# A change to a kernel

A Trainium2 kernel in Tile. Each change is traced through the code before it is run; then its result is given, and at the end why.

## The inputs

From the reference program:

~~~python
D_MODEL = 1024
BATCH = 1
SEQ = 1024
DEPTH = 1
DEC_BATCH = 1
DEC_SEQ = 256
PAST_LEN = 128
GRID_W = 64
GDN_HEADS = 4
GDN_DK = 128
GDN_DV = 128
CONV_K = 5
CHUNK = 64
ATT_HEADS = 4
ATT_KV_HEADS = 2
ATT_HD = 128
ATT_GROUP = ATT_HEADS // ATT_KV_HEADS
Q_BLOCK = 128
ROPE_THETA = 10000.0
D_FF = 4 * D_MODEL
EPS = 1e-6
GDN_QK = GDN_HEADS * GDN_DK
GDN_VW = GDN_HEADS * GDN_DV
GDN_CONV_W = 2 * GDN_QK + GDN_VW
ATT_Q = ATT_HEADS * ATT_HD
ATT_KV = ATT_KV_HEADS * ATT_HD
MIX_WIDTH = GDN_VW + ATT_Q
IN_SIZES = (GDN_CONV_W, GDN_VW, GDN_HEADS, GDN_HEADS, GDN_HEADS, GDN_HEADS, ATT_Q, ATT_KV, ATT_KV)
IN_WIDTH = sum(IN_SIZES)
kernel_name = "hybrid_bidir_gdn_axial_gqa_encoder"
_drawn_inputs = setup_inputs
def setup_inputs(seed: int = 0) -> dict:
    key = jax.random.key(seed)
    ks = jax.random.split(key, 20)
    f32 = jnp.float32
    def gain(k, shape):
        return 1.0 + 0.1 * jax.random.normal(k, shape, f32)
    dt = jnp.exp(jax.random.uniform(ks[6], (DEPTH, 2, GDN_HEADS), f32, math.log(0.001), math.log(0.1)))
    dt_bias = dt + jnp.log(-jnp.expm1(-dt))
    A_log = jnp.log(jax.random.uniform(ks[7], (DEPTH, 2, GDN_HEADS), f32, 1.0, 16.0))
    return {
        "x_prompt": jax.random.normal(ks[0], (BATCH, SEQ, D_MODEL), f32),
        "x_sample": jax.random.normal(ks[1], (DEC_BATCH, DEC_SEQ, D_MODEL), f32),
        "norm_mix_pre": gain(ks[2], (DEPTH, D_MODEL)),
        "w_in": jax.random.normal(ks[3], (DEPTH, D_MODEL, IN_WIDTH), f32) * D_MODEL ** -0.5,
        "conv_w": jax.random.normal(ks[4], (DEPTH, CONV_K, GDN_CONV_W), f32) * CONV_K ** -0.5,
        "A_log_f": A_log[:, 0],
        "A_log_b": A_log[:, 1],
        "dt_bias_f": dt_bias[:, 0],
        "dt_bias_b": dt_bias[:, 1],
        "gdn_norm_w": gain(ks[8], (DEPTH, GDN_DV)),
        "q_norm_w": gain(ks[9], (DEPTH, ATT_HD)),
        "k_norm_w": gain(ks[10], (DEPTH, ATT_HD)),
        "w_out": jax.random.normal(ks[11], (DEPTH, MIX_WIDTH, D_MODEL), f32) * MIX_WIDTH ** -0.5,
        "norm_mix_post": gain(ks[12], (DEPTH, D_MODEL)),
        "norm_mlp_pre": gain(ks[13], (DEPTH, D_MODEL)),
        "w_up": jax.random.normal(ks[14], (DEPTH, D_MODEL, D_FF), f32) * D_MODEL ** -0.5,
        "w_down": jax.random.normal(ks[15], (DEPTH, D_FF, D_MODEL), f32) * D_FF ** -0.5,
        "norm_mlp_post": gain(ks[16], (DEPTH, D_MODEL)),
    }
def setup_inputs(seed=0):
    import zlib
    import numpy as np
    out = dict(_drawn_inputs(seed))
    spreads = {}
    factors = {'q_norm_w': 3.855, 'k_norm_w': 3.766}
    for name, (base, spread) in spreads.items():
        noise = np.random.default_rng([zlib.crc32(name.encode()), seed]).standard_normal(out[name].shape)
        drawn = base * np.exp(spread * noise) if base else spread * noise
        out[name] = __import__('jax').numpy.asarray(drawn.astype(out[name].dtype))
    for name, factor in factors.items():
        out[name] = (out[name] * factor).astype(out[name].dtype)
    return out
~~~

## The kernel

This version passes the check below. Parts that the changes do not touch are left out, as marked.

~~~python
import math
from contextlib import ExitStack
import numpy as np
import concourse.bass as bass
import concourse.tile as tile
from concourse import mybir
F32 = mybir.dt.float32
F32R = mybir.dt.float32r
BF16 = mybir.dt.bfloat16
I32 = mybir.dt.int32
AF = mybir.ActivationFunctionType
ALU = mybir.AluOpType
AX = mybir.AxisListType
PSUM = bass.MemoryType.PSUM
DRAM = bass.MemoryType.DRAM
DM = 1024
NT = 10
TOK = 1280
NPR = 8
H = 4
KD = 8
FF = 4096
EPS = 1e-6
MAGIC = float(0x5F3759DF)
SEQS = ((0, 8), (8, 2))
Q = 2
LA = 15
VP = 2
NPB = 2
WI = 11
UT = 8
ORDER = (
    "K0 K0 K0 K0 E0 E0 E0 E0 K1 E0 K1 S0 K1 K1 L0 E1 E1 V0 V0 E1 E1 L0 E1 K2 K2 K2 K2 E2 E2 E2 V1 E2 E2 "
    "V1 S1 K3 S2 K3 K3 L1 L1 V2 K3 L2 V2 V3 V3 E3 L2 a0 a0 E3 E3 a4 E3 E3 a4 S3 L3 a5 L3 a5 a6 a6 a1 a1 "
    "a2 a2 a3 a3 a7 a7"
)
def consts():
    idx = np.arange(128)
    ident = np.eye(128, dtype=np.float32)
    lt = (idx[:, None] < idx[None, :]).astype(np.float32)
    le = (idx[:, None] <= idx[None, :]).astype(np.float32)
    cst = np.concatenate([ident, lt, lt.T, le, le.T], axis=1)
    t = np.arange(1024)
    inv = 10000.0 ** (-np.arange(32, dtype=np.float64) / 32)
    row = inv[:, None] * (t // 64)[None, :]
    col = inv[:, None] * (t % 64)[None, :]
    cos = np.concatenate([np.cos(row)] * 2 + [np.cos(col)] * 2)
    sin = np.concatenate([-np.sin(row), np.sin(row), -np.sin(col), np.sin(col)])
    rope = np.stack([cos, sin], axis=1).astype(np.float32)
    return np.ascontiguousarray(cst), np.ascontiguousarray(rope)
def build(ctx, tc, I, O):
    nc = tc.nc
    V, S, G, T, SP = nc.vector, nc.scalar, nc.gpsimd, nc.tensor, nc.sync
    def pool(name, bufs=1, side=None, space=None):
        kw = {}
        if side:
            kw["side"] = side
        if space is not None:
            kw["space"] = space
        return tc.tile_pool(name=name, bufs=bufs, **kw)
    def f32(ap):
        return ap.bitcast(F32)
    def split(hi, lo, src, heng=None, leng=None):
        (S.copy if heng is None else heng)(hi, src)
        (V if leng is None else leng).tensor_tensor(lo, src, f32(hi), ALU.subtract)
    def rsqrt(p, out, ss, n, inv_n, tag, x_out=None):
        x = x_out if x_out is not None else p.tile([128, n], F32, tag=f"{tag}x", name=f"{tag}x")
        xh = p.tile([128, n], F32, tag=f"{tag}h", name=f"{tag}h")
        y = p.tile([128, n], F32, tag=f"{tag}y", name=f"{tag}y")
        t = p.tile([128, n], F32, tag=f"{tag}t", name=f"{tag}t")
# ... lines 71 to 74 left out
        for i in range(3):
            if n == 1:
                V.scalar_tensor_tensor(t, y, xh, y, ALU.mult, ALU.mult)
            else:
                V.tensor_tensor(t, y, y, ALU.mult)
                V.tensor_tensor(t, t, xh, ALU.mult)
            V.scalar_tensor_tensor(out if i == 2 else y, t, 1.5, y, ALU.add, ALU.mult)
    const = ctx.enter_context(pool("const"))
    gcs = ExitStack()
    gc = gcs.enter_context(pool("gc", side="right"))
    ps = ctx.enter_context(pool("ps", space=PSUM))
    pst = ExitStack()
    ps2 = [pst.enter_context(pool("ps2", space=PSUM))]
    dr = ctx.enter_context(pool("dr", space=DRAM))
    eps = const.tile([128, 1], F32, name="eps")
    G.memset(eps, EPS)
    z_d = dr.tile([TOK, 512], F32, name="z_d")
    aqkv_d = [dr.tile([128, TOK], F32, name=f"aqkv{j}_d") for j in range(6)]
    arot_d = [dr.tile([128, TOK], F32, name=f"arot{j}_d") for j in range(8)]
    scale = 128.0 ** -0.5
    og_d = dr.tile([TOK, 512], F32, name="og_d")
    vis_d = [dr.tile([128, NT, 9, 128], F32, name=f"vis{h}_d") for h in range(H)]
    oT_d = dr.tile([128, NT, 4, 128], F32, name="oT_d")
    x1_d = dr.tile([TOK, DM], F32, name="x1_d")
    def mm_tile(name="mm"):
        return ps.tile([128, 512], F32, tag="mm", name=name, bufs=3)
    def b_tile(tag, bufs, own=None):
        def get(name=None):
            return (own or ps2[0]).tile([128, 512], F32, tag=tag, name=name or tag, bufs=bufs)
        return get
    tr_tile = b_tile("tr", 2, ps)
    tq_tile = b_tile("tq", 1)
    iv_tile = b_tile("iv", 1)
    at_tile = b_tile("at", 1)
    ch_tile = b_tile("ch", 2)
    po_tile = b_tile("po", 1)
    pd_tile = b_tile("pd", 3)
    def x_rows(t):
        return I["x_prompt"][t * 128:(t + 1) * 128] if t < NPR else I["x_sample"][(t - NPR) * 128:(t - NPR + 1) * 128]
    def y_rows(t):
        return O["y_prompt"][t * 128:(t + 1) * 128] if t < NPR else O["y_sample"][(t - NPR) * 128:(t - NPR + 1) * 128]
    tstack = ExitStack()
    tp_ = tstack.enter_context(pool("tp"))
    hstack = ExitStack()
    hp = hstack.enter_context(pool("hp"))
    h_hi = hp.tile([128, KD, TOK], F32R, name="h_hi")
    h_lo = hp.tile([128, KD, TOK], F32R, name="h_lo")
    gates = gc.tile([128, NT, 16], F32, name="gates")
# ... lines 123 to 126 left out
    def x_load(t):
        x = xs.tile([128, DM], F32, tag="x", name="x", bufs=3)
        SP.dma_start(out=x, in_=x_rows(t))
        return x
    x = x_load(0)
    ident = const.tile([128, 128], F32, name="ident")
    SP.dma_start(out=ident, in_=I["c_cst"][:, 0:128])
    wpre = xs.tile([128, DM], F32, name="wpre")
    SP.dma_start(out=wpre, in_=I["norm_mix_pre"].partition_broadcast(128))
    def to_T(p, xn, d_hi, d_lo, t):
        for g in range(2):
            tp = tr_tile("xt")
            for k in range(4):
                T.transpose(tp[:, k * 128:(k + 1) * 128], xn[:, (g * 4 + k) * 128:(g * 4 + k + 1) * 128], ident)
            src = tp.rearrange("p (k c) -> p k c", k=4)
            hi = d_hi[:, g * 4:g * 4 + 4, t * 128:(t + 1) * 128]
            lo = d_lo[:, g * 4:g * 4 + 4, t * 128:(t + 1) * 128]
            split(hi, lo, src)
    def x_proc(t, x):
        junk = xs.tile([128, DM], F32, tag="junk", name="junk", bufs=1)
        ss = xs.tile([128, 1], F32, tag="ss", name="ss", bufs=3)
        S.activation(junk, x, AF.Square, accum_out=ss)
        rs = xs.tile([128, 1], F32, tag="rs", name="rs", bufs=3)
        rsqrt(xs, rs, ss, 1, 1.0 / DM, "n0")
        xn = xs.tile([128, DM], F32, tag="xn", name="xn", bufs=2)
        V.scalar_tensor_tensor(xn, x, rs, wpre, ALU.mult, ALU.mult)
        to_T(xs, xn, h_hi, h_lo, t)
    w_in = I["w_in"]
    def load_block(segs):
        wts = []
        for k in range(KD):
            raw = xp.tile([128, 512], F32, tag="wraw", name="wraw", bufs=4)
# ... lines 159 to 162 left out
            whi = xp.tile([128, 512], F32R, tag="whi", name="whi", bufs=8)
            wlo = xp.tile([128, 512], F32R, tag="wlo", name="wlo", bufs=8)
# ... lines 165 to 167 left out
    def nat_mm(t, wts):
        tk = slice(t * 128, (t + 1) * 128)
        pm = mm_tile("pn")
        for k in range(KD):
            whi, wlo = wts[k]
            T.matmul(pm, lhsT=h_hi[:, k, tk], rhs=whi, start=(k == 0), stop=False)
            T.matmul(pm, lhsT=h_hi[:, k, tk], rhs=wlo, start=False, stop=False)
            T.matmul(pm, lhsT=h_lo[:, k, tk], rhs=whi, start=False, stop=(k == KD - 1))
        return pm
    def nat_z(t, wts):
        tk = slice(t * 128, (t + 1) * 128)
        pm = nat_mm(t, wts)
        th = xp.tile([128, 512], F32, tag="th", name="th", bufs=2)
        S.activation(th, pm, AF.Tanh, scale=0.5)
        zs = xp.tile([128, 4, 128], F32, tag="zs", name="zs", bufs=2)
        V.scalar_tensor_tensor(zs.rearrange("p a b -> p (a b)"), th, 1.0, pm, ALU.add, ALU.mult)
        G.tensor_tensor(zs, zs, gw[:, None, :].to_broadcast([128, 4, 128]), ALU.mult)
        SP.dma_start(out=z_d[tk], in_=zs.rearrange("p a b -> p (a b)"))
    x_proc(0, x)
    wz = load_block([(1536, 512)])
    gw = gc.tile([128, 128], F32, name="gw")
    SP.dma_start(out=gw, in_=I["gdn_norm_w"].partition_broadcast(128))
# ... lines 190 to 194 left out
    incl = gc.tile([128, 2, 128], F32, name="incl")
    SP.dma_start(out=incl, in_=I["c_cst"][:, 384:640].rearrange("p (a b) -> p a b", a=2))
    m_le, m_ge = incl[:, 0], incl[:, 1]
    strict = gc.tile([128, 2, 128], F32R, name="strict")
    G.dma_start(out=strict, in_=I["c_cst"][:, 128:384].rearrange("p (a b) -> p a b", a=2))
    r_lt, r_gt = strict[:, 0], strict[:, 1]
    m_lt, m_gt = f32(r_lt), f32(r_gt)
    identr = gc.tile([128, 128], F32R, name="identr")
    V.tensor_copy(identr, ident)
    nmask = gc.tile([128, 2, 128], F32R, name="nmask")
    V.tensor_scalar(nmask, f32(strict), -1e30, None, ALU.mult)
    ones1 = gc.tile([128, 1], F32, name="ones1")
    G.memset(ones1, 1.0)
    ssa = gc.tile([128, 6, NT], F32, name="ssa")
    rsa = const.tile([128, 6, NT], F32, name="rsa")
    nsa = const.tile([128, 4, NT], F32, name="nsa")
    nw = gc.tile([128, 2, 2], F32, name="nw")
    rows = xp.tile([60, 128], F32, name="rows")
    SP.dma_start(out=rows, in_=I["conv_w"].rearrange("k (c p) -> (k c) p", p=128))
    nrow = xp.tile([2, 2, 128], F32, name="nrow")
    for i, nm in enumerate(("q_norm_w", "k_norm_w")):
        SP.dma_start(out=nrow[i:i + 1, 0], in_=I[nm][None, :])
# ... lines 217 to 224 left out
    cw = gc.tile([128, 5, 12], F32, name="cw")
    V.tensor_scalar(cw.rearrange("p k c -> p (k c)"), pw[:, 0:60], 0.5, None, ALU.mult)
    gw_raw = xp.tile([128, KD, 16], F32, name="gw_raw")
    SP.dma_start(out=gw_raw, in_=w_in[:, 2048:2064].rearrange("(k p) c -> p k c", p=128))
    gw2 = xp.tile([128, KD, 32], F32R, name="gw2")
    split(gw2[:, :, 0:16], gw2[:, :, 16:32], gw_raw)
    for t0, n in ((0, 512), (512, 512), (1024, 256)):
# ... lines 232 to 236 left out
        gT = xp.tile([32, 512], F32, tag="gT", name="gT", bufs=2)
# ... lines 238 to 242 left out
        pv = pt[:, :m * 32].rearrange("p (j c) -> p j c", j=m)
        tmp = xp.tile([128, 4, 16], F32, tag="gtmp", name="gtmp", bufs=2)
# ... lines 245 to 251 left out
    ab = gt.tile([128, 2, 8], F32, name="ab")
    for i, nm in enumerate(("A_log_f", "A_log_b", "dt_bias_f", "dt_bias_b")):
        SP.dma_start(out=ab[:, i // 2, (i % 2) * 4:(i % 2) * 4 + 4], in_=I[nm].partition_broadcast(128))
    na = gt.tile([128, 8], F32, name="na")
    S.activation(na, ab[:, 0], AF.Exp)
    V.tensor_scalar(na, na, -1.0, None, ALU.mult)
    NG = NT * 8
    beta = gc.tile([128, NT, 8], F32, name="beta")
    gg = gt.tile([128, NT, 8], F32, name="gg")
    gtmp = gt.tile([128, 4, NT, 8], F32, name="gtmp2")
# ... lines 262 to 281 left out
    gr = gc.tile([128, 2, NT, 8], F32R, name="gr")
    split(gr[:, 0], gr[:, 1], gg)
    ones = gt.tile([128, 128], F32, name="ones")
    G.memset(ones, 1.0)
    cum = gc.tile([128, 3, NT, 8], F32, name="cum")
    pc = tr_tile("pc")[:, 0:240].rearrange("p (a t c) -> p a t c", a=3, t=NT)
    for d in range(2):
        gd = gg[:, :, 4 * d:4 * d + 4]
# ... lines 290 to 292 left out
    negc = gc.tile([128, NT, 8], F32, name="negc")
    V.tensor_scalar(negc, cum[:, 0], -1.0, None, ALU.mult)
    gts.close()
    gp = gst.enter_context(pool("gp", side="right"))
    rqa = gc.tile([128, H, NT], F32, name="rqa")
    sca = gc.tile([128, H, NT, 2], F32, name="sca")
    X64 = gp.tile([128, NT, 64], F32, name="X64")
    G.memset(X64, 0.0)
    def col(t):
        return slice(t * 128 + (2 if t >= NPR else 0), t * 128 + (2 if t >= NPR else 0) + 128)
    def proj_T(c, dst, segs):
        wts = []
        for g in range(2):
            raw = tp_.tile([128, 4, 128], F32, tag="wraw", name="wraw", bufs=2)
            SP.dma_start(out=raw, in_=w_in[g * 512:(g + 1) * 512, c:c + 128].rearrange("(k p) c -> p k c", p=128))
            whi = tp_.tile([128, 4, 128], F32R, tag="whi", name="whi", bufs=3)
            wlo = tp_.tile([128, 4, 128], F32R, tag="wlo", name="wlo", bufs=3)
            split(whi, wlo, raw)
            wts.append((whi, wlo))
        for t0, n, c0 in segs:
            pm = mm_tile("pt")
            for k in range(KD):
                whi, wlo = (w[:, k % 4] for w in wts[k // 4])
                T.matmul(pm[:, :n], lhsT=whi, rhs=h_hi[:, k, t0:t0 + n], start=(k == 0), stop=False)
                T.matmul(pm[:, :n], lhsT=whi, rhs=h_lo[:, k, t0:t0 + n], start=False, stop=False)
                T.matmul(pm[:, :n], lhsT=wlo, rhs=h_hi[:, k, t0:t0 + n], start=False, stop=(k == KD - 1))
            S.copy(dst[:, c0:c0 + n], pm[:, :n])
    def sum_sq(p, tp, n, ss):
        for j in range(n):
            junk = p.tile([128, 128], BF16, tag="gj", name="gj", bufs=1)
            S.activation(junk, tp[:, j * 128:(j + 1) * 128], AF.Square, accum_out=ss[:, j:j + 1])
    att = {}
    def att_proj(j):
        if not att:
            rope = gp.tile([128, 2, 1282], F32, tag="qk", name="rope", bufs=2)[:, :, 0:1024]
            SP.dma_start(out=rope, in_=I["c_rope"])
            att[0] = rope
        rope = att[0]
        c = (2064 + j * 128, 2576 + (j - 4) * 128, 2832 + (j - 6) * 128)[max(0, j - 2) // 2]
        raw = tp_.tile([128, TOK], F32, tag="cp", name="araw", bufs=2)
        proj_T(c, raw, ((0, 512, 0), (512, 512, 512), (1024, 256, 1024)))
        if j < 6:
            SP.dma_start(out=aqkv_d[j], in_=raw)
            xw = tp_.tile([128, TOK], F32, tag="cy", name="axw", bufs=1)
            for b in range(4):
                SP.dma_start(out=xw[b * 32:b * 32 + 32], in_=aqkv_d[j][(b ^ 1) * 32:(b ^ 1) * 32 + 32])
        yield
        for t0 in range(0, NT, 4):
            n = min(4, NT - t0)
            tp = at_tile("at")
            for i in range(n):
                T.transpose(tp[:, i * 128:(i + 1) * 128], raw[:, (t0 + i) * 128:(t0 + i + 1) * 128], ident)
            if j < 6:
                sum_sq(gp, tp, n, ssa[:, j, t0:t0 + n])
            else:
                cs = slice(t0 * 128, (t0 + n) * 128)
                vn = gp.tile([128, 512], F32, tag="kn", name="avn", bufs=3)[:, :n * 128]
                S.copy(vn, tp[:, :n * 128])
                SP.dma_start(out=arot_d[j][:, cs], in_=vn)
        if j >= 6:
            return
        rs = rsa[:, j]
        rsqrt(gp, rs, ssa[:, j], NT, 1.0 / 128, "na")
        w = nw[:, j // 4]
        for c0, n in ((0, 1024), (1024, 256)):
            cs = slice(c0, c0 + n)
            V.scalar_tensor_tensor(raw[:, cs], raw[:, cs], w[:, 0:1], rope[:, 0, :n], ALU.mult, ALU.mult)
            V.scalar_tensor_tensor(xw[:, cs], xw[:, cs], w[:, 1:2], rope[:, 1, :n], ALU.mult, ALU.mult)
        G.tensor_tensor(raw, raw, xw, ALU.add)
        if j >= 4:
            for t0 in range(0, NT, 4):
                n = min(4, NT - t0)
                pr = at_tile("prk")
                for i in range(n):
                    T.matmul(pr[:, i * 128:(i + 1) * 128], lhsT=rs[:, t0 + i:t0 + i + 1].to_broadcast([128, 128]), rhs=ident,
                             start=True, stop=True)
                cs = slice(t0 * 128, (t0 + n) * 128)
                V.tensor_tensor(raw[:, cs], raw[:, cs], pr[:, :n * 128], ALU.mult)
        else:
            V.tensor_scalar(rs, rs, scale, None, ALU.mult)
            V.tensor_scalar(nsa[:, j], rs, -1.0, None, ALU.mult)
        SP.dma_start(out=arot_d[j], in_=raw)
    def conv_proj(ct, dst):
        cp = tp_.tile([128, 1286], F32, tag="cp", name="cp", bufs=2)
        for c0 in (0, 1026, 1284):
            G.memset(cp[:, c0:c0 + 2], 0.0)
        proj_T(ct * 128, cp, ((0, 512, 2), (512, 512, 514), (1024, 256, 1028)))
        yield
        y = tp_.tile([128, 1282], F32, tag="cy", name="cy", bufs=1)
        S.activation(y, cp[:, 0:1282], AF.Copy, scale=cw[:, 0, ct:ct + 1])
        S.activation(dst, cp[:, 4:1286], AF.Copy, scale=cw[:, 4, ct:ct + 1])
        for i in range(1, 4):
            V.scalar_tensor_tensor(y, cp[:, i:i + 1282], cw[:, i, ct:ct + 1], y, ALU.mult, ALU.add)
        G.tensor_tensor(y, y, dst, ALU.add)
        S.activation(dst, y, AF.Tanh)
        V.scalar_tensor_tensor(dst, dst, 1.0, y, ALU.add, ALU.mult)
    qks, irks, Cs, Rms = {}, {}, {}, {}
    def gdn_qk(h):
        qk = gp.tile([128, 2, 1282], F32, tag="qk", name="qk", bufs=2)
        qks[h] = qk
        yield from conv_proj(4 + h, qk[:, 1])
        ssq = gp.tile([128, 2, NT], F32, tag="ssq", name="ssq", bufs=2)
        for t0 in range(0, NT, 4):
            n = min(4, NT - t0)
            tp = tq_tile("kt")
            for j in range(n):
                T.transpose(tp[:, j * 128:(j + 1) * 128], qk[:, 1, col(t0 + j)], ident)
            sum_sq(gp, tp, n, ssq[:, 1, t0:t0 + n])
            for d in range(2):
                kn = gp.tile([128, 4, 128], F32, tag="kn", name="kn", bufs=3)
                for j in range(n):
                    S.activation(kn[:, j], tp[:, j * 128:(j + 1) * 128], AF.Copy,
                                 scale=cum[:, 1, t0 + j, 4 * d + h:4 * d + h + 1])
                SP.dma_start(out=vis_d[h][:, t0:t0 + n, 6 - 4 * d], in_=kn[:, :n])
        yield
        yield from conv_proj(h, qk[:, 0])
        for t0 in range(0, NT, 4):
            n = min(4, NT - t0)
            tp = tq_tile("qt")
            for j in range(n):
                T.transpose(tp[:, j * 128:(j + 1) * 128], qk[:, 0, col(t0 + j)], ident)
            sum_sq(gp, tp, n, ssq[:, 0, t0:t0 + n])
        for a in range(2):
            SP.dma_start(out=vis_d[h][:, 0:NPR, 3 + a], in_=qk[:, a, 0:1024].rearrange("p (t c) -> p t c", c=128))
            SP.dma_start(out=vis_d[h][:, NPR:, 3 + a], in_=qk[:, a, 1026:1282].rearrange("p (t c) -> p t c", c=128))
        xq = gp.tile([128, 2, NT], F32, tag="xq", name="xq", bufs=2)
        rqk = gp.tile([128, 2, NT], F32, tag="rqk", name="rqk", bufs=2)
        fl = lambda a: a.rearrange("p c t -> p (c t)")
        rsqrt(gp, fl(rqk), fl(ssq), 2 * NT, 1.0, "ng", x_out=fl(xq))
        rq = rqa[:, h]
        V.tensor_scalar(rq, rqk[:, 0], 128.0 ** -0.5, None, ALU.mult)
        irk = gp.tile([128, NT], F32, tag="irk", name="irk", bufs=2)
        V.tensor_tensor(irk, xq[:, 1], rqk[:, 1], ALU.mult)
        rk2 = gp.tile([128, NT], F32, tag="rk2", name="rk2", bufs=2)
        V.tensor_tensor(rk2, rqk[:, 1], rqk[:, 1], ALU.mult)
        sc = sca[:, h]
        for d in range(2):
            V.tensor_tensor(sc[:, :, d], beta[:, :, 4 * d + h], rk2, ALU.mult)
        irks[h] = irk
    def gdn_v(h):
        vT = gp.tile([128, 1282], F32, tag="vT", name="vT", bufs=1)
        yield from conv_proj(8 + h, vT)
        irk = irks[h]
        for t0 in range(0, NT, 4):
            n = min(4, NT - t0)
            tp = tq_tile("vt")
            for j in range(n):
                T.transpose(tp[:, j * 128:(j + 1) * 128], vT[:, col(t0 + j)], ident)
            vn = gp.tile([128, 4, 128], F32, tag="kn", name="vn", bufs=3)
            for j in range(n):
                S.activation(vn[:, j], tp[:, j * 128:(j + 1) * 128], AF.Copy, scale=irk[:, t0 + j:t0 + j + 1])
            SP.dma_start(out=vis_d[h][:, t0:t0 + n, 5], in_=vn[:, :n])
    def gdn_e(h):
        qk, sc = qks[h], sca[:, h]
        C = gp.tile([128, NT, 2, 128], F32, tag="C", name="C", bufs=2)
        for t0, n in ((0, 2), (2, 2), (4, 2), (6, 2), (8, 2)):
            E = gp.tile([128, 2, 2, 128], F32, tag="E", name="E", bufs=2)
            pe = tr_tile("pe").rearrange("p (d j c) -> p d j c", d=2, j=2)
            for d in range(2):
                T.matmul(pe[:, d], lhsT=identr, rhs=nmask[:, 1 - d:2 - d].to_broadcast([128, 2, 128]), start=True, stop=False)
                R = gp.tile([128, 2, 2, 128], F32R, tag="ER", name="ER", bufs=1)
                (G if d == 0 else V).tensor_tensor(
                    R, incl[:, d][:, None, None, :].to_broadcast([128, 2, 2, 128]),
                    f32(gr[:, :, t0:t0 + 2, 4 * d + h])[:, :, :, None].to_broadcast([128, 2, 2, 128]), ALU.mult)
# ... lines 457 to 459 left out
            A = gp.tile([128, 2, 2, 128], F32, tag="A", name="A", bufs=1)
            for j in range(n):
                t = t0 + j
                pk = tr_tile("pk")
                T.matmul(pk[:, 0:256], lhsT=qk[:, 1, col(t)], rhs=qk[:, :, col(t)], start=True, stop=True)
                V.tensor_tensor(A[:, j], E[:, :, j], pk[:, None, 0:128].to_broadcast([128, 2, 128]), ALU.mult)
                for d in range(2):
                    V.scalar_tensor_tensor(C[:, t, d], pk[:, 128:256], sc[:, t, d:d + 1], E[:, d, j], ALU.mult, ALU.mult)
            SP.dma_start(out=vis_d[h][:, t0:t0 + n, 0], in_=A[:, :, 1])
            SP.dma_start(out=vis_d[h][:, t0:t0 + n, 7], in_=A[:, :, 0])
            if t0 < 8:
                yield
        Cs[h] = C
    def gdn_sub(h):
        C = Cs[h]
        Cc = gp.tile([128, 2, NT, 32], F32, tag="Cc", name="Cc", bufs=1)
        for b in range(4):
            bs = slice(32 * b, 32 * b + 32)
            S.mul(Cc[bs], C[bs, :, :, bs].rearrange("p t d c -> p d t c"), -1.0)
        Ct = gp.tile([128, NT, 32], F32, tag="Ct", name="Ct", bufs=1)
        V.transpose(Ct.rearrange("p t c -> p (t c)"), Cc[:, 0].rearrange("p t c -> p (t c)"))
        c_d = dr.tile([128, 2, NT, 32], F32, tag="c_d", name="c_d", bufs=2)
        SP.dma_start(out=c_d[:, 0], in_=Ct)
        SP.dma_start(out=c_d[:, 1], in_=Cc[:, 1])
        Rm = gp.tile([80, 32, 32], F32, tag="Rm", name="Rm", bufs=2)
        for b in range(4):
            SP.dma_start(out=Rm[20 * b:20 * b + 20], in_=c_d[32 * b:32 * b + 32].rearrange("j d t i -> (d t) j i"))
        G.memset(Rm.rearrange("p a b -> p (a b)")[:, 0:1024:33], 1.0)
        for p in range(31, 0, -1):
            n = 32 - p
            prod = gp.tile([80, 256], F32, tag="prod", name="prod", bufs=2)
            pv = prod[:, :p * n].rearrange("q (j c) -> q j c", j=p)
            V.tensor_tensor(pv, Rm[:, p, 0:p][:, :, None].to_broadcast([80, p, n]), Rm[:, p:p + 1, p:].to_broadcast([80, p, n]), ALU.mult)
            V.tensor_tensor(Rm[:, 0:p, p:], Rm[:, 0:p, p:], pv, ALU.add)
            G.memset(Rm[:, p, 0:p], 0.0)
        Rms[h] = Rm
        yield
    def gdn_lev(h):
        C, Rm = Cs[h], Rms[h]
        r_d = dr.tile([80, 32, 32], F32, tag="r_d", name="r_d", bufs=2)
        SP.dma_start(out=r_d, in_=Rm)
        Rc = gp.tile([128, 2, NT, 32], F32, tag="Rc", name="Rc", bufs=1)
        for b in range(4):
            bs = slice(32 * b, 32 * b + 32)
            SP.dma_start(out=Rc[bs].rearrange("j d t i -> j (d t) i"), in_=r_d[20 * b:20 * b + 20].rearrange("n j i -> j n i"))
        Rt = gp.tile([128, 2, NT, 32], F32, tag="Rt", name="Rt", bufs=1)
        fl4 = lambda a: a.rearrange("p d t c -> p (d t c)")
# ... lines 507 to 509 left out
        def blk(b, n=32):
            return slice(n * b, n * b + n)
        SD = (((0, 1), (2, 3)), ((1, 0), (3, 2)))
        ph = iv_tile("ph")[:, 0:320].rearrange("p (t c) -> p t c", t=NT)
        for t in range(NT):
            for d in range(2):
                for s, e in SD[d]:
                    T.matmul(ph[blk(e), t], lhsT=C[blk(s), t, d, blk(e)], rhs=Xc[d][blk(s), t], start=True, stop=True)
        Hs = gp.tile([128, NT, 32], F32, tag="Hs", name="Hs", bufs=1)
        S.copy(Hs, ph)
        py = iv_tile("py")[:, 0:320].rearrange("p (t c) -> p t c", t=NT)
        for t in range(NT):
            for d in range(2):
                for s, e in SD[d]:
                    T.matmul(py[blk(s), t], lhsT=Hs[blk(e), t], rhs=Yc[d][blk(e), t], start=True, stop=True)
        px = iv_tile("px")[:, 0:320].rearrange("p (t c) -> p t c", t=NT)
        for t in range(NT):
            for d in range(2):
# ... lines 528 to 539 left out
        H2 = gp.tile([128, NT, 64], F32, tag="H2", name="H2", bufs=1)
        for t0 in (0, 5):
# ... lines 542 to 547 left out
        for t0 in (0, 5):
# ... lines 549 to 555 left out
        SP.dma_start(out=vis_d[h][:, :, 1], in_=C[:, :, 1])
        SP.dma_start(out=vis_d[h][:, :, 8], in_=C[:, :, 0])
    FN = dict(K=gdn_qk, V=gdn_v, E=gdn_e, S=gdn_sub, L=gdn_lev, a=att_proj)
# ... lines 559 to 567 left out
    gp = gst.enter_context(pool("gs", side="right"))
    def vis_load(h, i, ts):
        both = []
        for d in range(2):
            vis = gp.tile([128, 6, 128], F32, tag="vis", name="vis", bufs=10)
            src = vis_d[h][:, ts[d], 3 - 3 * d:9 - 3 * d]
            for a, b in ((0, 6),) if i else ((2, 6),) if d == 0 else ((0, 3), (5, 6)):
                SP.dma_start(out=vis[:, a:b], in_=src[:, a:b])
            both.append(vis)
        return both
# ... lines 578 to 580 left out
    def load_rot(j, c0, n, hi, lo, leng):
        x = ap.tile([128, 512], F32, tag="ax", name="ax", bufs=3)[:, :n]
        SP.dma_start(out=x, in_=arot_d[j][:, c0:c0 + n])
        split(hi, lo, x, leng=leng)
    def load_k(kv):
        hi = ap.tile([128, TOK], F32R, tag="k_hi", name="k_hi", bufs=2)
        lo = ap.tile([128, TOK], F32R, tag="k_lo", name="k_lo", bufs=2)
        for c0, n in ((0, 512), (512, 512), (1024, 256)):
            load_rot(4 + kv, c0, n, hi[:, c0:c0 + n], lo[:, c0:c0 + n], V)
        return hi, lo
    def load_v(kv):
        hi = ap.tile([128, NT, 128], F32R, tag="v_hi", name="v_hi", bufs=2)
        lo = ap.tile([128, NT, 128], F32R, tag="v_lo", name="v_lo", bufs=2)
        fl = lambda a: a.rearrange("p t c -> p (t c)")
        for c0, n in ((0, 512), (512, 512), (1024, 256)):
            load_rot(6 + kv, c0, n, fl(hi)[:, c0:c0 + n], fl(lo)[:, c0:c0 + n], V)
        return hi, lo
    def s_tile():
        return ps.tile([128, 512], F32, tag="mm", name="ps_s", bufs=3)
    def p_slots():
        while True:
            for tag, n in (("wraw", 2), ("whi", 3), ("wlo", 3)):
                for _ in range(n):
                    yield tp_.tile([128, 512], F32, tag=tag, name="P", bufs=n)
            for _ in range(NPB):
                yield ap.tile([128, 512], F32, tag="P", name="P", bufs=NPB)
            for tag, n in (("cp", 2), ("cy", 1)):
                for _ in range(n):
                    x = tp_.tile([128, 2, 512], F32, tag=tag, name="P", bufs=n)
                    yield x[:, 0]
                    yield x[:, 1]
    P_slots = p_slots()
    def att_S(k, qc, j, t0, n, q0, q):
# ... lines 614 to 618 left out
        mx = ap.tile([128, 2], F32, tag="mx", name="mx", bufs=4)
        sm = ap.tile([128, 2], F32, tag="sm", name="sm", bufs=4)
# ... lines 621 to 641 left out
    def att_PV(v, t0, n, c, Ps, po):
        v_hi, v_lo = v
        w = len(Ps) * 128
        tp = tr_tile("ptr")
        for i, Pt in enumerate(Ps):
            T.transpose(tp[:, i * 128:(i + 1) * 128], Pt[c // 4][:, c % 4 * 128:c % 4 * 128 + 128], ident)
        p_hi = ap.tile([128, 512], F32R, tag="p_hi", name="p_hi", bufs=3)
        p_lo = ap.tile([128, 512], F32R, tag="p_lo", name="p_lo", bufs=3)
        split(p_hi[:, :w], p_lo[:, :w], tp[:, :w])
        T.matmul(po[:, :w], lhsT=v_hi[:, t0 + c], rhs=p_hi[:, :w], start=(c == 0), stop=False)
        T.matmul(po[:, :w], lhsT=v_hi[:, t0 + c], rhs=p_lo[:, :w], start=False, stop=False)
        T.matmul(po[:, :w], lhsT=v_lo[:, t0 + c], rhs=p_hi[:, :w], start=False, stop=(c == n - 1))
    groups = [(kv, g, t0, n, q0) for kv in range(2) for g in range(2) for t0, n in SEQS for q0 in range(t0, t0 + n, 4)]
    NGR = len(groups)
    ks, vs_, qcs, pend = {}, {}, {}, {}
    def load_q(i):
        kv, g, t0, n, q0 = groups[i]
        w = min(4, n) * 128
        hi = ap.tile([128, 512], F32R, tag="q_hi", name="q_hi", bufs=3)
        lo = ap.tile([128, 512], F32R, tag="q_lo", name="q_lo", bufs=3)
        load_rot(2 * kv + g, q0 * 128, w, hi[:, :w], lo[:, :w], G)
        qcs[i] = (hi, lo)
    def all_S():
        for i, (kv, g, t0, n, q0) in enumerate(groups):
            pend[i] = []
            for q in range(q0, q0 + min(4, n)):
                pend[i].append(att_S(ks[kv], qcs[i], 2 * kv + g, t0, n, q0, q))
                yield
    stream = all_S()
    def open_S(i):
        return sum(len(x) for j, p in pend.items() if j >= i for x in p)
    def need_S(i):
        while i < NGR and len(pend.get(i, ())) < min(4, groups[i][3]):
            next(stream)
# ... lines 676 to 682 left out
    oa = gp.tile([128, NT, H, 128], F32, name="oa")
    seen = {}
    state = {}
    def step(h, q, i, ts, n):
# ... lines 687 to 695 left out
        if i:
# ... lines 697 to 701 left out
            o1 = gp.tile([128, 2, 128], F32, tag="o1", name="o1", bufs=3)
            for d in range(2):
                hd = 4 * d + h
                r = gp.tile([128, 128], F32, tag="r", name="r", bufs=4)
# ... lines 706 to 711 left out
        vt = gp.tile([128, 2, 128], F32, tag="vt", name="vt", bufs=3)
# ... lines 713 to 715 left out
        if not last:
            for d in range(2):
                T.matmul(p3[:, d], lhsT=vs[d][2], rhs=vt[:, d], start=True, stop=True)
            Sn = gp.tile([128, 2, 128], F32, tag="St", name="St", bufs=10)
# ... lines 720 to 741 left out
    def finish(ts):
        zt = gp.tile([128, 2, H, 128], F32, tag="zt", name="zt", bufs=2)
        so = gp.tile([128, 2, H], F32, tag="so", name="so", bufs=2)
        for i, t in enumerate(ts):
            SP.dma_start(out=zt[:, i], in_=z_d[t * 128:(t + 1) * 128].rearrange("p (h c) -> p h c", h=H))
            for h in range(H):
                junk = gp.tile([128, 128], BF16, tag="gj", name="gj", bufs=1)
                S.activation(junk, oa[:, t, h], AF.Square, scale=rqa[:, h, t:t + 1], accum_out=so[:, i, h:h + 1])
        ro = gp.tile([128, 2, H], F32, tag="ro", name="ro", bufs=2)
# ... lines 751 to 758 left out
        for q, (t0, n) in enumerate(SEQS):
# ... lines 760 to 770 left out
    wraw = [wo.tile([128, DM], F32, tag="wo_lo", name=f"wo_raw{k}", bufs=KD + 1) for k in range(KD)]
    for k in range(KD):
        SP.dma_start(out=wraw[k], in_=I["w_out"][k * 128:(k + 1) * 128])
    def convert_w():
        for k in range(KD):
            whi = wo.tile([128, DM], F32R, name=f"wo_hi{k}")
            wlo = wo.tile([128, DM], F32R, tag="wo_lo", name=f"wo_lo{k}", bufs=KD + 1)
            split(whi, wlo, wraw[k])
            wts.append((whi, wlo))
            yield
    wcv = convert_w()
    def out_prep(t):
        tk = slice(t * 128, (t + 1) * 128)
        o_hi = wo.tile([128, 8, 128], F32R, tag="o_hi", name="o_hi", bufs=2)
        o_lo = wo.tile([128, 8, 128], F32R, tag="o_lo", name="o_lo", bufs=2)
        og = wo.tile([128, 512], F32, tag="og", name="og", bufs=1)
        SP.dma_start(out=og, in_=og_d[tk])
        tp = ch_tile("otr")
# ... lines 789 to 791 left out
        oa_t = wo.tile([128, 4, 128], F32, tag="oat", name="oa_t", bufs=1)
        SP.dma_start(out=oa_t, in_=oT_d[:, t])
        split(o_hi[:, 4:8], o_lo[:, 4:8], oa_t)
        return o_hi, o_lo
    wpo = wo.tile([128, DM], F32, name="wpo")
    SP.dma_start(out=wpo, in_=I["norm_mix_post"].partition_broadcast(128))
    def out_mm(t, o_hi, o_lo, p):
        ss = p.tile([128, 3], F32, tag="ss", name="ss", bufs=2)
        mix = p.tile([128, DM], F32, tag="mix", name="mix", bufs=1 if p is wo else 2)
# ... lines 801 to 812 left out
    for i, (kv, g, t0, n, q0) in enumerate(groups):
# ... lines 814 to 831 left out
        ot = ap.tile([128, 512], F32, tag="ot", name="ot", bufs=2)
        S.copy(ot[:, :w], po[:, :w])
        SP.dma_start(out=oT_d[:, q0:q0 + nq, kv * 2 + g], in_=ot[:, :w].rearrange("p (t c) -> p t c", t=nq))
# ... lines 835 to 839 left out
    HT = NT // 2
    HW = HT * 128
    SW = HW // 2
    NP = FF // 256
    ma = ctx.enter_context(pool("ma"))
    u0 = ctx.enter_context(pool("u0"))
    def place(p, i):
        return p, f"p{i}"
    def p_tile5(slot, shape=(4, SW), name="m", dt=F32):
        return slot[0].tile([128, *shape], dt, tag=slot[1], name=name, bufs=1)
    UP = ((0, 0), (1, 1), (4, 5), (5, 6), (3, 4), (6, 2), (2, 3))
# ... lines 851 to 857 left out
    wpm = pp.tile([128, DM], F32, name="wpm")
    SP.dma_start(out=wpm, in_=I["norm_mlp_pre"].partition_broadcast(128))
    def rsqrt_dm(p, ss):
        r = p.tile([128, 4], F32, tag="rsq", name="rsq", bufs=2)
        S.activation(r[:, 0:1], ss, AF.Sqrt, scale=1.0 / DM, bias=eps)
        V.tensor_scalar(r[:, 1:2], ss, -0.5 / DM, -0.5 * EPS, ALU.mult, ALU.add)
        yield
        V.reciprocal(r[:, 0:1], r[:, 0:1])
        V.scalar_tensor_tensor(r[:, 2:3], r[:, 0:1], r[:, 1:2], r[:, 0:1], ALU.mult, ALU.mult)
        V.scalar_tensor_tensor(r[:, 3:4], r[:, 2:3], 1.5, r[:, 0:1], ALU.add, ALU.mult)
        return r[:, 3:4]
    def run(g):
        try:
            while True:
                next(g)
        except StopIteration as e:
            return e.value
    def x_tile(t):
        x = pp.tile([128, DM], F32, tag="x", name="x", bufs=1)
        SP.dma_start(out=x, in_=x_rows(t))
        return x
    def out_norm(t, x, ss, mix):
        tk = slice(t * 128, (t + 1) * 128)
        V.tensor_tensor(ss[:, 0:1], ss[:, 0:1], ss[:, 1:2], ALU.add)
        rs = yield from rsqrt_dm(pp, ss[:, 0:1])
        V.scalar_tensor_tensor(x, mix, rs, x, ALU.mult, ALU.add)
        SP.dma_start(out=x1_d[tk], in_=x)
        S.activation(mix, x, AF.Square, accum_out=ss[:, 2:3])
        yield
        rs = yield from rsqrt_dm(pp, ss[:, 2:3])
        V.scalar_tensor_tensor(mix, x, rs, wpm, ALU.mult, ALU.mult)
    def halves(t):
        c0 = t % HT * 128
        for i in range(2):
            lo, n = max(c0, i * SW), min(c0 + 128, i * SW + SW) - max(c0, i * SW)
            if n > 0:
                yield i, slice(lo - i * SW, lo - i * SW + n), slice(lo - c0, lo - c0 + n)
# ... lines 895 to 914 left out
    def prep_m(j, i, leng=None):
        mh[j, i] = p_tile5(h_slot[j, i], name="mh", dt=F32R)
        ml[j, i] = p_tile5(mspare[0], name="ml", dt=F32R)
        split(mh[j, i], ml[j, i], mc[j, i], leng=leng)
        mtag[j, i], mspare[0] = mspare[0], m_slot[j, i]
    NF = 6
    PASSES = [*((p, (0,)) for p in range(NF)), *((p, (0, 1)) for p in range(NF, NP)), *((p, (1,)) for p in range(NF))]
    raws = {}
    def up_raw(n):
        p = PASSES[n][0]
        raws[n] = (u1 if n % 2 else u0).tile([128, KD, 256], F32, tag="uraw", name="uraw", bufs=1)
        SP.dma_start(out=raws[n], in_=I["w_up"][:, p * 256:(p + 1) * 256].rearrange("(k p) c -> p k c", p=128))
    NM = 6
# ... lines 928 to 969 left out
    def p_tile():
        nprod[0] += 1
        return (pd_tile, pd_tile, pd_tile, mm_tile, mm_tile, mm_tile, tr_tile, tr_tile)[(nprod[0] - 1) % 8]("pd")
    r_d = [dr.tile([128, NP, HW], F32, name=f"r{j}_d") for j in range(7)]
    a21_d = dr.tile([128, Q, HW], F32, name="a21_d")
    seq = [(n, i) for n in range(len(PASSES)) for i in range(7)]
    ua = {}
    def up_sums(n):
        a11, a12, a21, a22 = (raws[n][:, k:k + 4, f:f + 128] for f in (0, 128) for k in (0, 4))
        s = [uw.tile([128, 4, 128], F32, tag=f"us{x}", name="us", bufs=1) for x in range(4)]
        ua[n] = [a11, a12, a22, *s]
        eng = V if PASSES[n][1] != (0, 1) else G
        eng.tensor_tensor(s[0], a21, a22, ALU.add)
        eng.tensor_tensor(s[1], s[0], a11, ALU.subtract)
        eng.tensor_tensor(s[2], a11, a21, ALU.subtract)
        eng.tensor_tensor(s[3], a12, s[1], ALU.subtract)
    def up_w(n, i):
        if n not in ua:
            up_sums(n)
        hi = uw.tile([128, 4, 128], F32R, tag="uhi", name="uhi", bufs=3)
        lo = uw.tile([128, 4, 128], F32R, tag="ulo", name="ulo", bufs=3)
        split(hi, lo, ua[n][UP[i][0]])
        return hi, lo
    def up_mm(w, b, i):
        pm = p_tile()[:, :SW]
        for k in range(4):
            T.matmul(pm, lhsT=w[0][:, k], rhs=mh[b, i][:, k], start=(k == 0), stop=False)
            T.matmul(pm, lhsT=w[1][:, k], rhs=mh[b, i][:, k], start=False, stop=False)
            T.matmul(pm, lhsT=w[0][:, k], rhs=ml[b, i][:, k], start=False, stop=(k == 3))
        return pm
    def u_tile(tag):
        return ur.tile([128, SW], F32, tag=tag, name=tag, bufs=2)
    def relu2(x):
        S.activation(x, x, AF.Relu)
        S.activation(x, x, AF.Square)
# ... lines 1005 to 1007 left out
        def out(j, x):
            SP.dma_start(out=r_d[j][:, p, h * SW:h * SW + SW], in_=x)
# ... lines 1010 to 1048 left out
    DN = ((0, "b11", ((1, 1), (0, 0))), (1, "b21", ((0, 0),)), (5, "t3", ((1, 1), (0, 1))), (6, "b22", ((0, 1),)),
          (3, "t1", ((1, 1), (1, 0))), (2, "t4", ((1, 0),)), (4, "t2", ((1, 1),)))
    NC = NP // Q
    PART = [NP - Q - Q * n for n in range(NC)]
    NS = 7 * (NC - 1)
    slots = {}
    def ring(name, n, shape, dt=F32):
        return p_tile5(slots[name][n % len(slots[name])], shape, name, dt)
# ... lines 1057 to 1078 left out
    def r_src(n, s):
        return r_d[DN[s % 7][0]][:, PART[n]:PART[n] + Q]
    def down_r(s):
        fr[s] = ring("fr", s, (Q, HW))
        SP.dma_start(out=fr[s], in_=r_src(s // 7, s))
    def w_split(n, name, hi):
        raw, slot = db[n].pop(name)
        lo = p_tile5(db[n]["spare"], (Q, 512), "dl", F32R)
        split(hi, lo, raw, leng=G)
        db[n]["spare"] = slot
        return hi, lo
    def down_prep(s):
        n, i = divmod(s, 7)
        fo[s] = hi, lo = ring("fhi", s, (Q, HW), F32R), ring("flo", s, (Q, HW), F32R)
        S.copy(hi, fr[s])
        if i % 2:
            G.tensor_tensor(lo, fr[s], f32(hi), ALU.subtract)
        dw[s] = w_split(n, DN[i][1], ring("dhi", s, (Q, 512), F32R))
        yield
        if i % 2 == 0:
            V.tensor_tensor(lo, fr[s], f32(hi), ALU.subtract)
        del fr[s]
    def half(t, d):
        return acc[t][:, d * 512:(d + 1) * 512]
    seen_acc = set()
    def prod(r, w, c, targets):
        pm = p_tile()
        tk = slice(c * 128, c * 128 + 128)
# ... lines 1107 to 1163 left out
    acc = [ac.tile([128, DM], F32, name=f"acc{t}") for t in range(NT)]
    lrow, lwt, lraw = {}, {}, {}
    lslots = []
    def last_row(x):
        src = a21_d if x == (1, 0) else r_d[{(0, 0): 0, (0, 1): 1, (1, 1): 2}[x]][:, :Q]
        raw = (u0, u1)[len(lrow) % 2].tile([128, Q, HW], F32, tag="uraw", name="lr", bufs=1)
        SP.dma_start(out=raw, in_=src)
        lrow[x] = hi, lo = [p_tile5(lslots.pop(0), (Q, HW), "lrow", F32R) for _ in range(2)]
        split(hi, lo, raw)
    def last_w(x):
        raw, slot = lraw[x]
        lwt[x] = hi, lo = [p_tile5(lslots.pop(0), (Q, 512), "lwt", F32R) for _ in range(2)]
        split(hi, lo, raw, leng=G)
        lslots.append(slot)
# ... lines 1178 to 1207 left out
    SP.dma_start(out=wpf, in_=I["norm_mlp_post"].partition_broadcast(128))
    def rows_of(c, h):
        for g in range(2):
            lo, hi = max(c * 128, g * SW), min(c * 128 + 128, g * SW + SW)
            if hi > lo:
                t0 = g * HW + h * SW + lo - g * SW
                yield slice(lo - c * 128, hi - c * 128), t0, t0 + hi - lo
    def y_out(t0, t1, cs):
        return O["y_prompt"][t0:t1, cs] if t1 <= NPR * 128 else O["y_sample"][t0 - NPR * 128:t1 - NPR * 128, cs]
    def x1_tiles(c):
        x = (u1, u0)[c % 2].tile([128, 2, DM], F32, tag="uraw", name="x1", bufs=1)
        for h in range(2):
            for rs, t0, t1 in rows_of(c, h):
                SP.dma_start(out=x[rs, h], in_=x1_d[t0:t1])
        return x
    def fix(c):
        G.tensor_tensor(half(c, 1), half(c + HT, 1), half(c, 1), ALU.subtract)
        G.tensor_tensor(half(c + HT, 0), half(c + HT, 1), half(c + HT, 0), ALU.subtract)
    def rest(c, h, ss):
        t = c + h * HT
        last = (c, h) == (HT - 1, 1)
        r = ac.tile([128, 4], F32, tag="rsq", name="rsq", bufs=3)
# ... lines 1230 to 1250 left out
    for c in range(HT):
        tk = slice(c * 128, c * 128 + 128)
        for h in range(2):
            ss = ac.tile([128, 2], F32, tag="ss", name="ss", bufs=3)
# ... lines 1255 to 1273 left out
_INS = [
# ... lines 1275 to 1277 left out
_OUTS = {"y_prompt": (1024, DM), "y_sample": (256, DM)}
def kernel(**inputs):
# ... lines 1280 to 1282 left out
    arrays, I, O = {}, {}, {}
    cst, rope = consts()
    host = {k: np.ascontiguousarray(inputs[k][0]) for k in _INS}
    host["c_cst"], host["c_rope"] = cst, rope
    for name, a in host.items():
        arrays[f"in_{name}"] = a
        I[name] = nc.dram_tensor(f"in_{name}", a.shape, F32, kind="ExternalInput").ap()
    for name, shape in _OUTS.items():
        O[name] = nc.dram_tensor(f"out_{name}", shape, F32, kind="ExternalOutput").ap()
# ... lines 1292 to 1297 left out
~~~

## The check

Each version is built for the chip and then run in the instruction-level simulator with its race detector on. The run must end, and the outputs must be finite and agree with the reference within bounds. A version can fail by a data race, a semaphore race, a deadlock, NaN or inf, wrong values, a read of memory that it has not written, or a refusal by the build. The simulator fills memory that was never written with NaN and refuses most reads of bytes that still belong to an earlier tile. Tile gives a tile its slot at its first write; tiles of one tag take their slots in the order in which the code first writes them, while other ready work may be reordered; a deadlock over slots is found when the kernel is built.

## Change 1, to the kernel above

~~~diff
--- before.py
+++ after.py
@@ -30,9 +30,9 @@
 WI = 11
 UT = 8
 ORDER = (
-    "K0 K0 K0 K0 E0 E0 E0 E0 K1 E0 K1 S0 K1 K1 L0 E1 E1 V0 V0 E1 E1 L0 E1 K2 K2 K2 K2 E2 E2 E2 V1 E2 E2 "
-    "V1 S1 K3 S2 K3 K3 L1 L1 V2 K3 L2 V2 V3 V3 E3 L2 a0 a0 E3 E3 a4 E3 E3 a4 S3 L3 a5 L3 a5 a6 a6 a1 a1 "
-    "a2 a2 a3 a3 a7 a7"
+    "K0 K0 K0 V0 K0 K0 V0 E0 K1 E0 V0 E0 E0 K1 E0 K1 a6 K1 K1 a6 E1 a7 E1 E1 a7 E1 E1 V1 S0 K2 S0 V1 S0 K2 S0 V1 S0 K2 "
+    "S0 K2 S0 K2 S0 K3 L0 L1 K3 L0 L1 E2 V2 E2 K3 E2 K3 E2 V2 K3 E2 V2 V3 E3 a4 E3 V3 E3 a4 E3 V3 E3 S1 a5 S1 a5 S1 a0 "
+    "S1 S1 a0 S1 a1 S1 S1 a1 L2 L3 a2 L2 L3 a2 a3 a3"
 )
 def consts():
     idx = np.arange(128)
@@ -103,9 +103,7 @@
             return (own or ps2[0]).tile([128, 512], F32, tag=tag, name=name or tag, bufs=bufs)
         return get
     tr_tile = b_tile("tr", 2, ps)
-    tq_tile = b_tile("tq", 1)
-    iv_tile = b_tile("iv", 1)
-    at_tile = b_tile("at", 1)
+    tq_tile = iv_tile = at_tile = b_tile("fx", 3)
     ch_tile = b_tile("ch", 2)
     po_tile = b_tile("po", 1)
     pd_tile = b_tile("pd", 3)
@@ -390,7 +388,12 @@
     def gdn_qk(h):
         qk = gp.tile([128, 2, 1282], F32, tag="qk", name="qk", bufs=2)
         qks[h] = qk
-        yield from conv_proj(4 + h, qk[:, 1])
+        pk_, pq_ = conv_proj(4 + h, qk[:, 1]), conv_proj(h, qk[:, 0])
+        next(pk_)
+        yield
+        next(pq_)
+        next(pk_, None)
+        yield
         ssq = gp.tile([128, 2, NT], F32, tag="ssq", name="ssq", bufs=2)
         for t0 in range(0, NT, 4):
             n = min(4, NT - t0)
@@ -405,7 +408,8 @@
                                  scale=cum[:, 1, t0 + j, 4 * d + h:4 * d + h + 1])
                 SP.dma_start(out=vis_d[h][:, t0:t0 + n, 6 - 4 * d], in_=kn[:, :n])
         yield
-        yield from conv_proj(h, qk[:, 0])
+        next(pq_, None)
+        yield
         for t0 in range(0, NT, 4):
             n = min(4, NT - t0)
             tp = tq_tile("qt")
@@ -432,6 +436,7 @@
     def gdn_v(h):
         vT = gp.tile([128, 1282], F32, tag="vT", name="vT", bufs=1)
         yield from conv_proj(8 + h, vT)
+        yield
         irk = irks[h]
         for t0 in range(0, NT, 4):
             n = min(4, NT - t0)
@@ -450,17 +455,22 @@
             pe = tr_tile("pe").rearrange("p (d j c) -> p d j c", d=2, j=2)
             for d in range(2):
                 T.matmul(pe[:, d], lhsT=identr, rhs=nmask[:, 1 - d:2 - d].to_broadcast([128, 2, 128]), start=True, stop=False)
-                R = gp.tile([128, 2, 2, 128], F32R, tag="ER", name="ER", bufs=1)
-                (G if d == 0 else V).tensor_tensor(
-                    R, incl[:, d][:, None, None, :].to_broadcast([128, 2, 2, 128]),
-                    f32(gr[:, :, t0:t0 + 2, 4 * d + h])[:, :, :, None].to_broadcast([128, 2, 2, 128]), ALU.mult)
+                R = gp.tile([128, 2, 2, 128], F32R, tag="ER", name="ER", bufs=2)
+                gd = f32(gr[:, :, t0:t0 + 2, 4 * d + h])
+                if d == 0:
+                    for i in range(2):
+                        for j in range(2):
+                            S.activation(R[:, i, j], incl[:, d], AF.Copy, scale=gd[:, i, j:j + 1])
+                else:
+                    V.tensor_tensor(R, incl[:, d][:, None, None, :].to_broadcast([128, 2, 2, 128]),
+                                    gd[:, :, :, None].to_broadcast([128, 2, 2, 128]), ALU.mult)
                 for i in range(2):
                     T.matmul(pe[:, d], lhsT=(r_gt, r_lt)[d], rhs=R[:, i], start=False, stop=(i == 1))
             S.activation(E, pe, AF.Exp)
             A = gp.tile([128, 2, 2, 128], F32, tag="A", name="A", bufs=1)
             for j in range(n):
                 t = t0 + j
-                pk = tr_tile("pk")
+                pk = tq_tile("pk")
                 T.matmul(pk[:, 0:256], lhsT=qk[:, 1, col(t)], rhs=qk[:, :, col(t)], start=True, stop=True)
                 V.tensor_tensor(A[:, j], E[:, :, j], pk[:, None, 0:128].to_broadcast([128, 2, 128]), ALU.mult)
                 for d in range(2):
@@ -470,30 +480,35 @@
             if t0 < 8:
                 yield
         Cs[h] = C
-    def gdn_sub(h):
-        C = Cs[h]
-        Cc = gp.tile([128, 2, NT, 32], F32, tag="Cc", name="Cc", bufs=1)
-        for b in range(4):
-            bs = slice(32 * b, 32 * b + 32)
-            S.mul(Cc[bs], C[bs, :, :, bs].rearrange("p t d c -> p d t c"), -1.0)
-        Ct = gp.tile([128, NT, 32], F32, tag="Ct", name="Ct", bufs=1)
-        V.transpose(Ct.rearrange("p t c -> p (t c)"), Cc[:, 0].rearrange("p t c -> p (t c)"))
-        c_d = dr.tile([128, 2, NT, 32], F32, tag="c_d", name="c_d", bufs=2)
-        SP.dma_start(out=c_d[:, 0], in_=Ct)
-        SP.dma_start(out=c_d[:, 1], in_=Cc[:, 1])
-        Rm = gp.tile([80, 32, 32], F32, tag="Rm", name="Rm", bufs=2)
-        for b in range(4):
-            SP.dma_start(out=Rm[20 * b:20 * b + 20], in_=c_d[32 * b:32 * b + 32].rearrange("j d t i -> (d t) j i"))
-        G.memset(Rm.rearrange("p a b -> p (a b)")[:, 0:1024:33], 1.0)
+    def gdn_sub(pair):
+        Rm = gp.tile([80, 2, 32, 32], F32, tag="Rm", name="Rm", bufs=1)
+        for i in range(2):
+            h = 2 * pair + i
+            C = Cs[h]
+            Cc = gp.tile([128, 2, NT, 32], F32, tag="Cc", name="Cc", bufs=1)
+            for b in range(4):
+                bs = slice(32 * b, 32 * b + 32)
+                S.mul(Cc[bs], C[bs, :, :, bs].rearrange("p t d c -> p d t c"), -1.0)
+            Ct = gp.tile([128, NT, 32], F32, tag="Ct", name="Ct", bufs=1)
+            V.transpose(Ct.rearrange("p t c -> p (t c)"), Cc[:, 0].rearrange("p t c -> p (t c)"))
+            c_d = dr.tile([128, 2, NT, 32], F32, tag="c_d", name="c_d", bufs=2)
+            SP.dma_start(out=c_d[:, 0], in_=Ct)
+            SP.dma_start(out=c_d[:, 1], in_=Cc[:, 1])
+            for b in range(4):
+                SP.dma_start(out=Rm[20 * b:20 * b + 20, i], in_=c_d[32 * b:32 * b + 32].rearrange("j d t i -> (d t) j i"))
+            Rms[h] = Rm[:, i]
+        G.memset(Rm.rearrange("p h a b -> p h (a b)")[:, :, 0:1024:33], 1.0)
+        yield
         for p in range(31, 0, -1):
             n = 32 - p
-            prod = gp.tile([80, 256], F32, tag="prod", name="prod", bufs=2)
-            pv = prod[:, :p * n].rearrange("q (j c) -> q j c", j=p)
-            V.tensor_tensor(pv, Rm[:, p, 0:p][:, :, None].to_broadcast([80, p, n]), Rm[:, p:p + 1, p:].to_broadcast([80, p, n]), ALU.mult)
-            V.tensor_tensor(Rm[:, 0:p, p:], Rm[:, 0:p, p:], pv, ALU.add)
-            G.memset(Rm[:, p, 0:p], 0.0)
-        Rms[h] = Rm
-        yield
+            prod = gp.tile([80, 2, 256], F32, tag="prod", name="prod", bufs=1)
+            pv = prod[:, :, :p * n].rearrange("q h (j c) -> q h j c", j=p)
+            V.tensor_tensor(pv, Rm[:, :, p, 0:p][:, :, :, None].to_broadcast([80, 2, p, n]),
+                            Rm[:, :, p:p + 1, p:].to_broadcast([80, 2, p, n]), ALU.mult)
+            V.tensor_tensor(Rm[:, :, 0:p, p:], Rm[:, :, 0:p, p:], pv, ALU.add)
+            G.memset(Rm[:, :, p, 0:p], 0.0)
+            if p % 5 == 0:
+                yield
     def gdn_lev(h):
         C, Rm = Cs[h], Rms[h]
         r_d = dr.tile([80, 32, 32], F32, tag="r_d", name="r_d", bufs=2)
~~~

### Trace

**1. The diff, hunk by hunk.**
- ORDER: a new interleaving. Tokens `a6` and `a7` now come early, and `S` occurs only as `S0` and `S1`.
- PSUM: `tq_tile`, `iv_tile` and `at_tile` become one tag `fx` with 3 slots.
- `gdn_qk`: the two `conv_proj` generators are interleaved, and a yield is added after each.
- `gdn_v`: one more yield before `irk`.
- `gdn_e`: `ER` goes from 1 slot to 2; the d=0 product moves from G to four `S.activation` Copies; `pk` moves from tag `tr` to `fx`.
- `gdn_sub`: handles a pair; `Rm` is [80,2,32,32] with 1 slot, `prod` is [80,2,256] with 1 slot, and yields are added.

**2. Do the token counts match the generators?** The driver is left out. In the old ORDER, K had 3 yields and 4 tokens, V 1 and 2, E 4 and 5, a 1 and 2: tokens = yields + 1.
- K now has 4 yields. K0 through K3 each occur 5 times.
- V has 2 yields, and each occurs 3 times.
- S has one yield plus p = 30, 25, 20, 15, 10, 5, so 7 yields. S0 occurs 5 + 3 = 8 times and S1 3 + 2 + 1 + 2 = 8.
- E has 5 each, L 2 each, a0..a7 2 each.

The counts agree.

**3. Dictionaries.** `irks[0]` is set in the 5th K0, and the 3rd V0 comes later; V1, V2 and V3 likewise. `Cs[0]` and `Cs[1]` are set by the 5th E0 and 5th E1, both before the first S0. `Rms` is set in the first S token, but L0 comes after the 8th S0, when row p=1 has been handled. Nothing is read before it is named.

**4. PSUM space.** Before: mm 3 + tr 2 + tq, iv, at 1 each = 8 banks. After: 3 + 2 + 3 = 8. Unchanged.

**5. SBUF space.** `Rm` was 2 × 4096 bytes and is 8192 × 1. `prod` was 2 × 1024 and is 2048 × 1. `ER` grows by 2048 bytes. The total cannot be formed from the printed lines, and the growth is small.

**6. New operands.** `pv` holds p·n ≤ 16·16 = 256 elements per half, which fits. `Rm[:, :, 0:p, p:]` is one partition dim and three free dims. `S.activation(R[:, i, j], incl[:, d], AF.Copy, scale=gd[:, i, j:j+1])` takes a [128,1] scale in SBUF, a form that `conv_proj` also uses; the Trainium skill allows scale as a per-partition pointer operand. Writing F32R from ScalarE occurs in `split` too. `pk` is read from PSUM by VectorE, one PSUM input per instruction. These are legal.

**7. Tag `cp` (2 slots).** K token 1 takes one for the k conv, token 2 takes one for the q conv and then consumes the first. V1 around K2: V1 cp, K2 cp, V1's conv frees one, then K2's second. Around K3: the q cp is live while V2 takes the other, and K3 token 4 precedes V2 token 2. Never three live.

**8. Tag `cy` (1 slot).** The order "V3 E3 a4 E3 V3 E3 a4" writes a4's `xw` (cy) before V3's `y`, and `xw` is held until a4's second token. V3's `y` must wait for work coded later. Does that work need V3's `y`? a4's second token uses `raw`, `xw`, `rope` and `fx` tiles; V3 writes no `fx` tile until its third token, which is coded after it. Ready work can pass, so this is not a cycle by itself.

**9. Tag `qk` (2 slots).** Writers of this tag: `qk = gp.tile([128, 2, 1282], ..., tag="qk", ..., bufs=2)` in each `gdn_qk`, and `rope = gp.tile([128, 2, 1282], F32, tag="qk", name="rope", bufs=2)` in `att_proj`. The latter stands under `if not att:`, without a test on j, so the first att token of any j makes and loads it with `SP.dma_start(out=rope, in_=I["c_rope"])`.

In the old ORDER the first att token is `a0`, after every K and after E2. In the new one it is `a6`, after K1's third token and before K2.

Order of first writes:
- qk0 at the 2nd K0 token: slot 0.
- qk1 at the 2nd K1 token: slot 1.
- rope at the first `a6`. E0's five tokens are all coded before, as are the K0 uses, so qk0 can be released and rope takes slot 0.
- qk2 at the 2nd K2 token. E1 is finished in the code, so it takes slot 1.
- qk3 at the 2nd K3 token.

When is rope released? Its last readers are the `V.scalar_tensor_tensor` instructions on `raw` (with `rope[:, 0, :n]`) and on `xw` (with `rope[:, 1, :n]`) for j=3, the last token in ORDER. Slot 0 is therefore gone until the end. qk3 can only take qk2's slot.

**10. Can qk2 be released before qk3 is needed?** qk2's readers include `T.matmul(pk[:, 0:256], lhsT=qk[:, 1, col(t)], rhs=qk[:, :, col(t)])` in all five E2 tokens. The sequence is "K3 L0 L1 K3 L0 L1 E2 V2 E2 K3 E2 K3 E2 V2 K3 E2". K3's second token writes `dst` = qk3[:,1] before the first E2. Could this merely be delayed, as in step 8, while E2 runs ahead? The question is whether E2 needs anything behind qk3.

E2's `pk` is now `tq_tile("pk")`, tag `fx`. K3's third token, between E2's 2nd and 3rd, makes `tp = tq_tile("kt")`, also `fx`, and first writes it with `T.transpose(tp[...], qk[:, 1, col(t0 + j)], ident)` from qk3. Tiles of one tag are first written in code order. So:
- E2's third block's `pk` follows `kt` in tag `fx`;
- `kt` needs qk3 written;
- qk3 needs qk2's slot;
- qk2's release needs E2's third, fourth and fifth blocks.

That is a cycle on every schedule. Without `fx` sharing, rope's early claim would also meet `a0` to `a3`, coded later still: rope cannot be freed sooner.

**11. Could an unseen line break the cycle?** Lines 559 to 567 are left out. Filling `att` there would make the printed `if not att:` idle, and nothing shown suggests it. The printed allocation decides.

**12. Remaining places.** Tag `C` (2 slots): C2 is written after L0 has ended, C3 after L1. The single `Rm` is rewritten in S1, after L0 and L1 have read it. `ER` with 2 slots is consumed within its block. `kn` with 3 slots drains to DMA. No further fault in these tags.

**13. Weighing.** The certain fault is in steps 9 and 10: `a6` claims a `qk` slot for rope until the end, qk3 waits for qk2, and E2's later `pk` tiles wait behind K3's `kt` in `fx`. No wrong data would come of it, since Tile holds the write back. The `cy` wait in step 8 is only a delay, and the space growth is a small risk. The expectation is a deadlock over slots, found while the kernel is built.

Verdict before the run: it deadlocks (chance of passing: 5 in 100).

### Result

The version deadlocked.

~~~text
DeadlockException: Deadlock detected!
Tile cp_3563 (needed by I-3564, InstMemset from kernel.py::376) is waiting for a slot of tag 'cp' (without tag= or offset=, a tile's tag is its name) of pool 'tp' (bufs=2); all of that tag's slots are held by cp_2965, cp_3323.
Tile qk_2964 (needed by I-3419, InstActivation from kernel.py::381) is waiting for a slot of tag 'qk' (without tag= or offset=, a tile's tag is its name) of pool 'gp' (bufs=2); all of that tag's slots are held by qk_2467, rope_1897.
Tile cy_3781 (needed by I-3782, InstActivation from kernel.py::380) is waiting for a slot of tag 'cy' (without tag= or offset=, a tile's tag is its name) of pool 'tp' (bufs=1); all of that tag's slots are held by cy_3417.
Tile pt_3965 (needed by I-3966, InstMatmult from kernel.py::314) is waiting for a slot of tag 'mm' of pool 'ps' (bufs=3); all of that tag's slots are held by pt_3579, pt_3605, pt_3631.
Tile wraw_4433 (needed by I-4434, InstDMACopy from kernel.py::305) is waiting for a slot of tag 'wraw' (without tag= or offset=, a tile's tag is its name) of pool 'tp' (bufs=2); all of that tag's slots are held by wraw_4080, wraw_4427.
Tile whi_4082 (needed by I-4084, InstTensorCopy from kernel.py::64) is waiting for a slot of tag 'whi' (without tag= or offset=, a tile's tag is its name) of pool 'tp' (bufs=3); all of that tag's slots are held by whi_3955, whi_3961, whi_4076.
Tile E_3890 (needed by I-3905, InstActivation from kernel.py::469) is waiting for a slot of tag 'E' (without tag= or offset=, a tile's tag is its name) of pool 'gp' (bufs=2); all of that tag's slots are held by E_3752, E_3790.
Tile pe_4171 (needed by I-4172, InstMatmult from kernel.py::457) is waiting for a slot of tag 'tr' of pool 'ps' (bufs=2); all of that tag's slots are held by pe_3891, pe_4045.
[cut]
~~~

## Why change 1 failed

Another version passed the same check. Against the failing version (the hunks that bear on the fault; one other is left out):

~~~diff
--- before.py
+++ after.py
@@ -321,11 +321,11 @@
             S.activation(junk, tp[:, j * 128:(j + 1) * 128], AF.Square, accum_out=ss[:, j:j + 1])
     att = {}
     def att_proj(j):
-        if not att:
+        if not att and j < 6:
             rope = gp.tile([128, 2, 1282], F32, tag="qk", name="rope", bufs=2)[:, :, 0:1024]
             SP.dma_start(out=rope, in_=I["c_rope"])
             att[0] = rope
-        rope = att[0]
+        rope = att.get(0)
         c = (2064 + j * 128, 2576 + (j - 4) * 128, 2832 + (j - 6) * 128)[max(0, j - 2) // 2]
         raw = tp_.tile([128, TOK], F32, tag="cp", name="araw", bufs=2)
         proj_T(c, raw, ((0, 512, 0), (512, 512, 512), (1024, 256, 1024)))
~~~

Rule, applied by the message: a tile keeps its slot until its last access, and, as given with the task, tiles of one tag are first written in code order.

`if not att:` lets the first attention token of any j create `rope` under tag `qk` (`bufs=2`). The new ORDER puts `a6` before every K2. `rope` is read until `a3`, the last token, so one slot remains for qk2 and then qk3. The message shows it: `qk_2964` waits, with the slots held by `qk_2467` and `rope_1897`. `qk_2964` is K3's tile and `qk_2467` likely K2's.

I-3419 (`S.activation(dst, cp[:, 4:1286], ...)`) therefore waits for E2, the last reader of qk2. The first `pk` of E2's third block, now `tq_tile("pk")`, follows K3's `kt` in tag `fx`, and `kt` reads qk3. That closes the cycle. The `fx` link comes from the code: the printed part of the message has no `fx` line. The waits on `cp`, `cy`, `mm` and others queue behind it.

The repair's `if not att and j < 6:` lets `a6` and `a7`, which never use rope, go without it. The first claimant becomes `a4`, coded after all of K3 and E2; `att.get(0)` covers the missing entry. This is a cure for the `qk` cycle.

The original kernel has the same `if not att:`; its ORDER protected it, with `a0` the first attention token, after every K and E2.

On a chip. The build stops while the instructions are being ordered, so no program exists and nothing reaches a chip.

The trace in hindsight. Steps 9 and 10 decided it: `rope` claimed by `a6`, qk3 left with qk2's slot, and `pk` behind `kt` in `fx`. The printed waits for `qk` match by name. The token counts of step 2 (5 K, 3 V, 8 S, 5 E) and the `cp` count of step 7 recount correctly.



The side remark in step 10, that without `fx` sharing rope "cannot be freed sooner", shows no cycle by itself; that case is not run. Step 11 rested on left-out lines; the result settles it, since `rope_1897` was made in `gp` before `qk_2467`. The `cy` wait of step 8 is not what blocked: `cy` is held by `cy_3417`, likely K3's own conv, stuck on qk3.

To carry over. When a change reorders work whose first caller lazily allocates a long-lived tile in a shared tag, find the new first caller and count the slots left until that tile's last reader. Then check whether merged tags force that slot's remaining readers behind the tile that is waiting for it.
